# A change to a kernel

A Trainium2 kernel in raw Bass. Each change is traced through the code before it is run; then its result is given, and at the end why.

## The inputs

From the reference program:

~~~python
D_MODEL = 1024
BATCH = 1
SEQ = 256
DEPTH = 1
DEC_BATCH = 8
DEC_SEQ = 1
PAST_LEN = 1024
PAGE_SIZE = 128
SSM_EXPAND = 2
D_INNER = SSM_EXPAND * D_MODEL
SSM_HEAD_DIM = 64
SSM_HEADS = D_INNER // SSM_HEAD_DIM
SSM_GROUPS = 4
SSM_HEADS_PER_GROUP = SSM_HEADS // SSM_GROUPS
D_STATE = 128
CONV_WIDTH = 4
CONV_DIM = D_INNER + 2 * SSM_GROUPS * D_STATE
SSD_CHUNK = 128
ATTN_HEAD_DIM = 64
HEADS_PER_DIL_GROUP = 4
DIL_GROUPS = ((128, 1), (512, 4), (2048, 16))
N_ATTN_HEADS = HEADS_PER_DIL_GROUP * len(DIL_GROUPS)
ATTN_WIDTH = N_ATTN_HEADS * ATTN_HEAD_DIM
ATTN_OUT_WIDTH = HEADS_PER_DIL_GROUP * ATTN_HEAD_DIM
PROJ_SIZES = (D_INNER, CONV_DIM, SSM_HEADS, ATTN_WIDTH, ATTN_WIDTH, ATTN_WIDTH, D_MODEL, D_MODEL)
D_IN_PROJ = D_INNER + CONV_DIM + SSM_HEADS + 3 * ATTN_WIDTH + 2 * D_MODEL
N_EXPERTS = 32
TOP_K = 4
D_FF = D_MODEL
SWIGLU_LIMIT = 7.0
SWIGLU_ALPHA = 1.702
MOE_BLOCK = 128
ALPHA = (2.0 * DEPTH) ** 0.25
BETA = (8.0 * DEPTH) ** -0.25
~~~

The reference program's inputs, by name, type and shape:

~~~text
x_prompt: float32 [1, 256, 1024]
x_sample: float32 [8, 1, 1024]
state_ssm: float32 [1, 8, 32, 64, 128]
state_conv: float32 [1, 8, 3, 3072]
cache_kv_w128: float32 [1, 8, 128, 2, 4, 64]
cache_kv_w512: float32 [1, 8, 512, 2, 4, 64]
cache_kv_w2048: float32 [1, 8, 2048, 2, 4, 64]
w_in: float32 [1, 1024, 9504]
conv_w: float32 [1, 4, 3072]
conv_b: float32 [1, 3072]
dt_bias: float32 [1, 32]
a_log: float32 [1, 32]
d_skip: float32 [1, 32]
ssm_norm_g: float32 [1, 2048]
w_out_ssm: float32 [1, 2048, 1024]
w_out_attn: float32 [1, 256, 1024]
w_out: float32 [1, 1024, 1024]
ln1_g: float32 [1, 1024]
ln1_b: float32 [1, 1024]
w_router: float32 [1, 1024, 32]
b_router: float32 [1, 32]
w_gate_up: float32 [1, 32, 1024, 2048]
b_gate_up: float32 [1, 32, 2048]
w_down: float32 [1, 32, 1024, 1024]
b_down: float32 [1, 32, 1024]
ln2_g: float32 [1, 1024]
ln2_b: float32 [1, 1024]
~~~

## The kernel

This version passes the check below. Parts that the changes do not touch are left out, as marked.

~~~python
from contextlib import ExitStack
import numpy as np
import concourse.bass as bass
from concourse import mybir
F32 = mybir.dt.float32
F32R = mybir.dt.float32r
I32 = mybir.dt.int32
U32 = mybir.dt.uint32
ALU = mybir.AluOpType
ACT = mybir.ActivationFunctionType
X = mybir.AxisListType.X
P = 128
D = 1024
KT = D // P
TP, TS = 256, 8
T = TP + TS
INNER, HEADS, HP, NST, GROUPS = 2048, 32, 64, 128, 4
# ... lines 18 to 20 left out
ZT, XT, QT, GT = 16, 24, 18, 16
B0, C0, X0 = 0, 4, 8
Q0, K0, V0 = 0, 6, 12
Z_AT, Q_AT, G_AT = XT, XT + ZT, XT + ZT + QT
NT = 74
DT_COL = INNER + CONV_DIM
NH, DH, HG = 12, 64, 4
# ... lines 28 to 34 left out
NE, TOPK, FF = 32, 4, 1024
LIMIT, SW_ALPHA = 7.0, 1.702
BLK = 64
MAX_OV = 16
MAX_BLK = NE + MAX_OV
CH = 2048
RING = 5
# ... lines 42 to 44 left out
HSN = 2
# ... lines 46 to 48 left out
NQ, QW = 4, 32
def bc(ap, shape):
    return ap.broadcast_to(shape)
def build(nc, x_prompt, x_sample, state_ssm, state_conv, cache_kv_w128, cache_kv_w512, cache_kv_w2048, w_in,
# ... lines 53 to 61 left out
    def S(name):
        if name not in sems:
            sems[name] = keep.enter_context(nc.semaphore(name))
        return sems[name]
# ... lines 66 to 68 left out
        def then(self, ins):
            self.n = self.n + 1
            ins.then_inc(self.sem, 1)
            self.eng.wait_ge(self.sem, self.n)
    with keep:
        def sb(stack, name, shape, dt=F32):
            return stack.enter_context(nc.sbuf_tensor(name, shape, dt))
        psum = keep.enter_context(nc.psum_tensor("psum", [P, 8, 512], F32))
        bank = [psum[:, i, :] for i in range(8)]
        STAGES = {
            "act_stage": ("aln_done", "aw_done", "sexp_done", "sln_done", "sw_done", "gexp_done", "gmT_ready",
                          "ystd_ready", "ynorm_ready"),
            "pool_stage": ("ones_ready", "zero_ready", "ident_ready", "pj_clear", "ysum_ready", "ysamp_done"),
# ... lines 82 to 88 stand in the diff
            return S(next(s for s, names in STAGES.items() if name in names))
        def reached(name):
            s, names = next((s, names) for s, names in STAGES.items() if name in names)
            return S(s), names.index(name) + 1
        ident = sb(keep, "ident", [P, P])
        ones = sb(keep, "ones", [P, P])
        later = sb(keep, "later", [P, P])
# ... lines 96 to 99 left out
        with ExitStack() as raw:
            wraw = sb(raw, "wraw", [P, RING, CH])
# ... lines 102 to 112 left out
        def place(words, name, shape, dt=F32):
            with ExitStack() as spot:
                if words:
                    sb(spot, name + "_gap", [P, words])
                return sb(spot, name, shape, dt)
        SM, XB = 0, 912
        QK = XB + XT * T
        ZA = QK + QT * T
        SA = ZA + ZT * T
        XX = SA + 7680
        HA = XX + 2 * KT * T
        ARENA = HA + 9104
# ... lines 125 to 131 stand in the diff
        qkv = place(QK, "qkv", [P, QT, T])
        zz = place(ZA, "zz", [P, ZT, T])
# ... lines 134 to 145 left out
        dts = place(SA + 3072, "dts", [HEADS, 8, T])
        bgu_rows = place(SA + 5184, "bgu_rows", [NE, 2 * FF])
        gn_rows = place(SA + 7232, "gn_rows", [ZT, P])
        ctmp = place(HA + 4096, "ctmp", [P, 3, 2, T])
# ... lines 150 to 153 left out
        cbm = place(SA + 5376, "cbm", [P, 2, P])
        ctile = place(SA + 5632, "ctile", [P, HPG, P])
# ... lines 156 to 165 stand in the diff
        masks = place(XB + 3072, "masks", [P, 3, 3 * P])
        bias = place(XB + 4224, "bias", [P, 2, 3 * P])
# ... lines 168 to 172 left out
        pa = place(HA + 4096, "pa", [P, NH, 3 * P])
# ... lines 174 to 251 left out
        def raw_ready(eng, n):
            eng.wait_ge(S(f"raw_landed{n % RING}"), 16 * (n // RING + 1))
# ... lines 254 to 257 left out
        def half_of(ring, m):
            return ring[:, (m // 2) % RING, :].rearrange("p (k n) -> p k n", k=KT)[:, :, (m % 2) * P:(m % 2) * P + P]
        def high_of(m):
            return wh[:, m % HL, :].rearrange("p (k n) -> p k n", k=KT)
        def w_in_col(u):
# ... lines 263 to 267 left out
                return 256 * (u - 12)
            return DT_COL + HEADS + 256 * (u - 20)
# ... lines 270 to 275 stand in the diff
            return two.rearrange("p a n -> p (a n)")
        def moe_sem(m):
# ... lines 278 to 284 left out
        def _(sp):
            def load(n, dst, src):
                sp.dma_start(dst, src).then_inc(S(f"raw_landed{n % RING}"), 16)
            def move_cache(n):
                b, part = divmod(n, 6)
                gi, i, of = (2, part, 4) if part < 4 else (5 - part, 0, 1)
                w = DIL[gi][0]
                row = 2 * HG * DH
                words = (w - 1) * row // of
                src = caches[gi][0, b].rearrange("w t h e -> (w t h e)")[row + i * words:row + (i + 1) * words]
                dst = sample_kv[gi][0, b].rearrange("w t h e -> (w t h e)")[i * words:(i + 1) * words]
                sp.dma_start(dst.rearrange("(p c) -> p c", p=P), src.rearrange("(p c) -> p c", p=P)).then_inc(
                    S("copies_out"), 16)
            sp.dma_start(x_tok[:, 0:2, :], x_prompt[0].rearrange("(t p) d -> p t d", p=P)).then_inc(S("x_in"), 16)
            sp.dma_start(x_tok[0:TS, 2, :], x_sample.rearrange("b s d -> (b s) d")).then_inc(S("x_in"), 16)
            pieces = iter(range(6 * TS))
            def decay_in(it):
                gi, c = divmod(it, 2)
                if it >= 3:
                    sp.wait_ge(S("ssd_y"), it - 2)
# ... lines 305 to 325 stand in the diff
                    sp.wait_ge(S("a_out"), 16)
                if u in (9, 11, 13):
                    decay_in((u - 9) // 2)
                elif u >= 19 and u % 2 and u < 13 + 4 * GROUPS:
# ... lines 330 to 341 stand in the diff
                else:
                    sp.wait_ge(S("native_used"), i - RING + 1)
# ... lines 344 to 348 left out
                elif i == N_SSM:
# ... lines 350 to 361 left out
            for gi, (w, _) in enumerate(DIL):
                for kv in range(2):
# ... lines 364 to 367 left out
                    else:
                        sp.dma_start(prompt_kv[gi][0, 0, w - TP:w, kv].rearrange("(t p) h e -> p t (h e)", p=P),
                                     kvtok[:, :, f:f + 2, :].rearrange("p t f c -> p t (f c)")).then_inc(S("kv_out"), 16)
                    sp.dma_start(sample_kv[gi][0, :, w - 1, kv].rearrange("b h e -> b (h e)"),
# ... lines 372 to 377 stand in the diff
                    "e (p a) n -> p (e a n)", a=2)).then_inc(moe_sem(m), 16)
# ... lines 379 to 432 left out
        def _(pool):
            own = Chain(pool, "pool_chain")
            g = nc.gpsimd
            g.memset(ones[:, :], 1.0).then_inc(stage("ones_ready"), 1)
            g.memset(step64[:, :], float(BLK)).then_inc(S("pool_z"), 1)
            g.memset(zero[:, :], 0.0).then_inc(stage("zero_ready"), 1)
            g.memset(ident[:, :], 0.0).then_inc(S("pool_z"), 1)
            pool.wait_ge(S("pool_z"), 2)
            g.affine_select(out=ident[:, :], in_=ident[:, :], compare_op=ALU.not_equal, fill=1.0, base=0,
                            pattern=[[-1, P]], channel_multiplier=1).then_inc(stage("ident_ready"), 1)
            with nc.allow_non_contiguous_dma(reason="32 words"):
                g.dma_start(hcol[:, 0:1], dt_bias.rearrange("a h -> h a")).then_inc(S("cols_in"), 16)
                g.dma_start(hcol[:, 1:2], a_log.rearrange("a h -> h a")).then_inc(S("cols_in"), 16)
                g.dma_start(hcol[:, 3:4], d_skip.rearrange("a h -> h a")).then_inc(S("cols_in"), 16)
            own.then(g.memset(later[:, :], 1.0))
            g.affine_select(out=later[:, :], in_=later[:, :], compare_op=ALU.is_ge, fill=0.0, base=0,
# ... lines 449 to 476 stand in the diff
            pool.wait_ge(S("pssm_out"), 16 * GROUPS)
# ... lines 478 to 488 left out
            for gi, (w, _) in enumerate(DIL):
                if w > TP:
                    dst = prompt_kv[gi][0, 0, 0:w - TP].rearrange("(p a) t h e -> p a (t h e)", p=P)
                    g.dma_start(dst, bc(zero[:, :].unsqueeze(1), [P, (w - TP) // P, 512])).then_inc(
# ... lines 493 to 495 left out
            g.tensor_tensor(strict[:, :], later[:, :], ident[:, :], ALU.subtract).then_inc(S("ecol_ready"), 1)
# ... lines 497 to 535 left out
            rows_ = x1[0:TS, 2, :]
            pool.wait_ge(S("ysamp_ready"), 3)
            pool.wait_ge(S("ln2_in"), 32)
            g.tensor_tensor(rows_, yjunk[:, :], ysamp[:, :], ALU.add).then_inc(stage("ysum_ready"), 1)
            pool.wait_ge(*reached("ynorm_ready"))
            own.then(g.tensor_tensor(rows_, rows_, lnp[0:TS, 0, :], ALU.mult))
            g.tensor_tensor(rows_, rows_, lnp[0:TS, 1, :], ALU.add).then_inc(stage("ysamp_done"), 1)
# ... lines 543 to 545 left out
        def _(act):
# ... lines 547 to 551 left out
            act.dma_start(wdt[:, :, :], w_in_v[:, :, DT_COL:DT_COL + HEADS]).then_inc(S("wdt_in"), 16)
            act.dma_start(bgu_rows[:, :], b_gate_up[0]).then_inc(S("rows_in"), 16)
            act.dma_start(gn_rows[:, :], ssm_norm_g[0].rearrange("(a b) -> a b", b=P)).then_inc(S("rows_in"), 16)
            act.wait_ge(*reached("params_psum"))
            for i in range(2):
                a.activation(cs[:, 12 * i:12 * i + 12, 0:29], bank[i][:, 0:12 * 32].rearrange(
                    "p (f c) -> p f c", c=32)[:, :, 0:29], ACT.Copy).then_inc(S("params_ready"), 1)
            a.activation(bgu[:, :, :], bank[2].rearrange("p (f e) -> p f e", e=NE), ACT.Copy).then_inc(
                S("params_ready"), 1)
            a.activation(gn[:, :], bank[3][:, 0:ZT], ACT.Copy).then_inc(S("params_ready"), 1)
# ... lines 562 to 577 stand in the diff
                if m < XT:
                    u, k = divmod(m, 2)
                    act.wait_ge(S("params_ready"), 4)
                    if u >= 3:
                        act.wait_ge(S("conv_done"), u - 2)
                    w = cs[:, conv_tile(m), :]
                    a.activation(xbc[:, m, :], out, ACT.Copy)
                    a.activation(ctmp[:, u % 3, k, :], out, ACT.Identity, bias=w[:, 4:5], scale=w[:, 3:4]).then_inc(
                        S("bank_free"), 1)
                elif m < Q_AT:
                    a.activation(zz[:, m - Z_AT, :], out, ACT.Silu).then_inc(S("bank_free"), 1)
                elif m < G_AT:
                    a.activation(qkv[:, m - Q_AT, :], out, ACT.Copy).then_inc(S("bank_free"), 1)
                else:
                    a.activation(gates[:, m - G_AT, :], out, ACT.Sigmoid).then_inc(S("bank_free"), 1)
                if m + HL < NT:
                    high(m + HL)
            def conv_silu(u):
                act.wait_ge(S("ctmp_done"), u + 1)
                act.wait_ge(S("tail_psum"), u + 1)
                a.activation(xbc[:, 2 * u:2 * u + 2, :], ctmp[:, u % 3, :, :], ACT.Silu).then_inc(S("conv_done"), 1)
            def tails_out(half):
                act.wait_ge(S("tail_psum"), 6 * half + 6)
                if half == 0:
                    a.activation(tail[:, 16:24, :], psum[0:11, 3:5, :].rearrange("p b (f c) -> p (b f) c", c=P),
                                 ACT.Copy).then_inc(S("tail_ready"), 1)
                    a.activation(tail[:, 0:4, :], bank[5][0:11, :].rearrange("p (f c) -> p f c", c=P),
                                 ACT.Copy).then_inc(S("tail_ready"), 1)
                else:
                    a.activation(tail[:, 4:16, :], psum[0:11, 0:3, :].rearrange("p b (f c) -> p (b f) c", c=P),
                                 ACT.Copy).then_inc(S("tail_ready"), 1)
            for u in range(XT // 2):
                slot(2 * u)
                slot(2 * u + 1)
                if u == 0:
                    act.wait_ge(*reached("dt_abs"))
                    own.then(a.activation(dts[:, 1, :], dts[:, 1, :], ACT.Exp))
                    a.activation(dts[:, 1, :], dts[:, 1, :], ACT.Ln, bias=1.0).then_inc(S("dt_ln"), 1)
                    act.wait_ge(S("cols_in"), 48)
                    a.activation(hcol[:, 2:3], hcol[:, 1:2], ACT.Exp).then_inc(S("dt_ln"), 1)
                if u == 1:
                    act.wait_ge(*reached("acum_ready"))
                    a.activation(dts[:, 4, 0:TP], dts[:, 4, 0:TP], ACT.Exp, scale=-1.0).then_inc(S("dt_exp"), 1)
                    a.activation(hcol[:, 4:5], acum[:, 1, P - 1:P], ACT.Exp).then_inc(S("dt_exp"), 1)
                    a.activation(dts[:, 7, 8:16], dts[:, 3, TP:T], ACT.Exp).then_inc(S("dt_exp"), 1)
                    act.dma_start(a_scratch, acum[:, :, :].rearrange("h c l -> h (c l)")).then_inc(S("a_out"), 16)
                if u == 3:
# ... lines 625 to 632 stand in the diff
                if u == 7:
# ... lines 634 to 645 left out
            def ssd_prepare(it):
# ... lines 647 to 650 left out
                a.activation(btok[:, it % 2, :], bank[1][:, 0:P], ACT.Copy).then_inc(S("btok_ready"), 1)
# ... lines 652 to 663 left out
            def first_state(gi):
# ... lines 665 to 668 left out
                a.activation(s0[:, :], bank[5], ACT.Copy).then_inc(S("s0_ready"), 1)
            def state_out(gi):
                act.wait_ge(S("hturn_psum"), gi + 1)
                a.activation(hT[:, :], bank[5], ACT.Copy).then_inc(S("hout_ready"), 1)
                act.wait_ge(S("hout_ready"), gi + 1)
# ... lines 674 to 679 stand in the diff
                    act.wait_ge(S("conv_out"), 48)
                    act.wait_ge(S("conv_done"), 12)
# ... lines 682 to 685 left out
                if it + 1 < 2 * GROUPS:
# ... lines 687 to 691 left out
            act.wait_ge(S("ssd_y"), 2 * GROUPS)
            act.wait_ge(S("ssd_state"), 2 * GROUPS)
            slot(58)
# ... lines 695 to 701 stand in the diff
            slot(60)
# ... lines 703 to 713 left out
            for gi in range(GROUPS):
                act.wait_ge(S("var_ready"), gi + 1)
# ... lines 716 to 722 stand in the diff
                             ACT.Copy).then_inc(S("kvtok_ready"), 1)
            slot(70)
            slot(71)
            act.wait_ge(*reached("qkvs_psum"))
            act.wait_ge(S("pssm_out"), 16 * GROUPS)
            a.activation(qkvs[:, 0:16, :], psum[0:TS, 0:4, :].rearrange("p b (f c) -> p (b f) c", c=P),
                         ACT.Copy).then_inc(S("qkvs_ready"), 1)
            a.activation(qkvs[:, 16:18, :], bank[4][0:TS, 0:2 * P].rearrange("p (f c) -> p f c", c=P),
                         ACT.Copy).then_inc(S("qkvs_ready"), 1)
# ... lines 732 to 744 left out
            for i in range(HSN):
                act.wait_ge(S(f"hs_out{i}"), 16 * (TS // HSN))
            act.wait_ge(S("hs_read"), TS)
            load_keys(0)
            load_keys(1)
            act.wait_ge(S("tile_done"), NT)
# ... lines 751 to 851 left out
            a.activation(orow[:, :], bank[2], ACT.Copy).then_inc(S("orow_ready"), 1)
            rows_, s = x1[0:TS, 2, :], sums
            a.activation(yjunk[:, :], rows_, ACT.Copy, scale=ALPHA).then_inc(S("ysamp_ready"), 1)
            act.wait_ge(S("sums_done"), 1)
            for half in range(2):
                a.activation(ysamp[:, 512 * half:512 * half + 512], bank[7][QW * half:QW * half + TS, :],
                             ACT.Copy).then_inc(S("ysamp_ready"), 1)
# ... lines 859 to 868 left out
            a.activation(rows_, rows_, ACT.Identity, bias=s[:, 2:3], scale=s[:, 5:6]).then_inc(stage("ynorm_ready"), 1)
            act.wait_ge(*reached("ysamp_done"))
            act.dma_start(y_sample.rearrange("b s d -> (b s) d"), rows_).then_inc(S("ys_out"), 16)
            act.wait_ge(S("ys_out"), 16)
        @block.vector
        def _(dve):
            v = nc.vector
            own = Chain(dve, "dve_chain")
            for k in range(KT):
                dve.wait_ge(S("xh_done"), k + 1)
# ... lines 879 to 885 stand in the diff
            low(1)
# ... lines 887 to 889 left out
            low(2)
            low(3)
            dve.wait_ge(*reached("ones_ready"))
            dve.wait_ge(S("cols_in"), 48)
            dve.wait_ge(*reached("dt_raw"))
# ... lines 895 to 904 left out
            own.then(v.scalar_tensor_tensor(out=dts[:, 2, :], in0=dts[:, 0, :], scalar=0.0, in1=dts[:, 1, :],
                                            op0=ALU.max, op1=ALU.add))
            own.then(v.tensor_scalar(dts[:, 3, :], dts[:, 2, :], hcol[:, 2:3], -1.0, ALU.mult, ALU.mult))
            for c in range(2):
                own.then(v.tensor_tensor_scan(acum[:, c, :], ones[0:HEADS, :], dts[:, 3, c * P:(c + 1) * P], 0.0,
                                              ALU.mult, ALU.add))
            for c in range(2):
                last = v.tensor_scalar(dts[:, 4, c * P:(c + 1) * P], acum[:, c, :], acum[:, c, P - 1:P], None,
# ... lines 913 to 919 stand in the diff
                S("dt_ready"), 1)
            steps = Chain(dve, "conv_steps")
            def convolve(u):
                dve.wait_ge(S("bank_free"), 2 * u + 2)
# ... lines 924 to 934 left out
            for u in range(1, XT // 2):
                convolve(u - 1)
                low(2 * u + 4)
                low(2 * u + 5)
            convolve(11)
            low(28)
            low(29)
# ... lines 942 to 949 stand in the diff
                gi, c = divmod(it, 2)
                heads = slice(gi * HPG, (gi + 1) * HPG)
# ... lines 952 to 954 left out
                x = bank[0].rearrange("p (h e) -> p h e", e=HP)
                v.tensor_tensor(xdt[:, it % 2, :].rearrange("p (h e) -> p h e", e=HP), x,
                                per_head(dtok[:, c, heads], HP), ALU.mult)
# ... lines 958 to 964 stand in the diff
                    S("scores_ready"), 1)
            def ssd_finish(it):
                gi, c = divmod(it, 2)
                cols = slice(c * P, (c + 1) * P)
# ... lines 969 to 975 stand in the diff
                    dve.wait_ge(S("s0_ready"), gi + 1)
                    if gi:
                        dve.wait_ge(S("pssm_out"), 16 * gi)
                    h = hT[:, :].rearrange("p (h e) -> p h e", e=HP)
                    own.then(v.tensor_tensor(h, s0[:, :].rearrange("p (h e) -> p h e", e=HP),
# ... lines 981 to 1033 stand in the diff
                low(m)
            for gi in range(GROUPS):
# ... lines 1036 to 1038 left out
            for gi in range(GROUPS):
# ... lines 1040 to 1104 left out
            def query_times_keys(b):
# ... lines 1106 to 1108 left out
                at = 2 * (b % 2)
# ... lines 1110 to 1142 left out
            for gi in range(3):
                n = keys[gi]
                part = ss[:, gi * HG:(gi + 1) * HG, 0:n]
                at = bank[4][QW:QW + TS, 0:256] if gi == 2 else bank[4 + gi][0:TS, :]
# ... lines 1147 to 1191 left out
            def scaled_rows(t, nth, done):
                r = P if t < 2 else TS
                st = lnst[0:r, t, :]
                for half in range(2):
                    cols = slice(512 * half, 512 * half + 512)
                    xs_ = x1[0:r, t, cols]
# ... lines 1198 to 1201 left out
                for half in range(2):
                    cols = slice(512 * half, 512 * half + 512)
                    xs_ = x1[0:r, t, cols]
# ... lines 1205 to 1359 left out
        def _(pe):
# ... lines 1361 to 1371 left out
            tr(bank[3][:, 0:ZT], gn_rows[:, :], ident[0:ZT, 0:ZT]).then_inc(stage("params_psum"), 1)
            pe.wait_ge(S("x_in"), 32)
            for k in range(KT):
                if k == 4:
                    pe.wait_ge(S("params_ready"), 4)
                for t in range(3):
                    r = P if t < 2 else TS
                    last = tr(bank[(k + 4) % 8][:, t * P:t * P + r], x_tok[0:r, t, k * P:(k + 1) * P], ident[0:r, 0:r])
# ... lines 1380 to 1389 stand in the diff
                    mm(out, hi[:, k, :], xl[:, k, :], start=False, stop=False)
                    last = mm(out, lo[:, k, :], xh[:, k, :], start=False, stop=(k == KT - 1))
                last.then_inc(S("tile_done"), 1)
            def unit(u):
                project(2 * u)
# ... lines 1395 to 1408 stand in the diff
                mm(out, wdt_h[:, k, :], xl[:, k, :], start=False, stop=False)
                last = mm(out, wdt_l[:, k, :], xh[:, k, :], start=False, stop=(k == KT - 1))
            last.then_inc(stage("dt_raw"), 1)
            unit(1)
# ... lines 1413 to 1428 stand in the diff
                unit(u)
                conv_tails(u - 1)
            def ssd_prepare(it):
                gi, c = divmod(it, 2)
                cols = slice(c * P, (c + 1) * P)
# ... lines 1434 to 1439 left out
                pe.wait_ge(S("conv_done"), 6 + 2 * gi)
# ... lines 1441 to 1443 left out
                mm(bank[1][:, P:2 * P], xbc[:, B0 + gi, cols], xbc[:, C0 + gi, cols], start=True, stop=True).then_inc(
                    S("ssd_prep"), 1)
            def ssd_finish(it):
# ... lines 1447 to 1456 left out
                for h in range(HPG):
                    q, f = h % 2, h // 2
                    out = bank[4][q * HP:(q + 1) * HP, f * P:(f + 1) * P]
                    last = mm(out, xdt[:, it % 2, h * HP:(h + 1) * HP], acb[:, it % 3, h, :], start=True, stop=(c == 0))
                    if c == 1:
                        last = mm(out, s0[:, h * HP:(h + 1) * HP], ctile[:, h, :], start=False, stop=True)
                last.then_inc(S("ssd_y"), 1)
                mm(bank[5], btok[:, it % 2, :], xw[:, it % 2, :], start=True, stop=True).then_inc(S("ssd_state"), 1)
            def turn_state(gi):
                pe.wait_ge(S("hT_ready"), gi + 1)
# ... lines 1467 to 1492 stand in the diff
                    turn_state(it // 2 - 1)
# ... lines 1494 to 1500 stand in the diff
            def square_sums(gi):
                pe.wait_ge(S("ysq_sum"), gi + 1)
                mm(bank[gi][:, 0:T], ones[:, :], ysq[:, gi % 2, 0, :], start=True, stop=True).then_inc(S("ss_psum"), 1)
            unit(32)
            pe.wait_ge(S("hs_read"), TS)
# ... lines 1506 to 1511 left out
            pe.wait_ge(S("var_ready"), GROUPS)
            pe.wait_ge(S("hout_ready"), GROUPS)
# ... lines 1514 to 1522 left out
            last.then_inc(stage("qkvs_psum"), 1)
            def scores(h):
# ... lines 1525 to 1528 left out
                rows_ = slice(DH * (h % 2), DH * (h % 2) + DH)
# ... lines 1530 to 1562 left out
            def weights_times_v(m):
                hg, gi = divmod(m, 3)
                pe.wait_ge(S("pT_ready"), m + 1)
                rows_ = slice(DH * (hg % 2), DH * (hg % 2) + DH)
# ... lines 1567 to 1573 left out
            def query_spread(b):
                if b >= 2:
                    pe.wait_ge(S("qk_made"), b - 1)
                one = bc(ident[0:TS, b:b + 1], [TS, P])
                q = qkvs[:, 0:6, :].rearrange("b f c -> b (f c)")
                at = 2 * (b % 2)
# ... lines 1580 to 1596 left out
            for n in range(NH + 1):
                if n == 4:
                    pe.wait_ge(S("qk_done"), TS)
                    pe.wait_ge(S("score_read"), NH)
                    for h in range(NH):
                        gi, hg = divmod(h, HG)
                        k = keys[gi]
                        at = bank[4][QW:QW + TS, hg * k:hg * k + k] if gi == 2 else bank[4 + gi][0:TS, hg * k:hg * k + k]
# ... lines 1605 to 1659 left out
            def turn_rows(t, ks):
                r = P if t < 2 else TS
                for k in ks:
                    at = (bank[6 + k // 4][:, (k % 4) * P:(k % 4 + 1) * P], bank[k // 4][:, (k % 4) * P:(k % 4 + 1) * P],
# ... lines 1664 to 1681 left out
            def logits_part(t, i):
                at = bank[2] if t == 1 else bank[4]
# ... lines 1684 to 1688 left out
            def logits_sum(t):
                at = (bank[5][:, P:P + NE], bank[3][:, 0:NE], bank[5][0:TS, P + NE:P + 2 * NE])[t]
# ... lines 1691 to 1777 left out
            def combine(b, final):
# ... lines 1779 to 1781 left out
                for t in range(2):
                    for half in range(2):
                        rows_ = slice(BLK * half, BLK * half + BLK)
# ... lines 1785 to 1834 left out
~~~

## The check

Each version is built for the chip and then run in the instruction-level simulator with its race detector on. The run must end, and the outputs must be finite and agree with the reference within bounds. A version can fail by a data race, a semaphore race, a deadlock, NaN or inf, wrong values, a read of memory that it has not written, or a refusal by the build. The simulator fills memory that was never written with NaN and refuses most reads of bytes that still belong to an earlier tile. The race detector takes semaphore waits and drains, with what follows from them, as order. Queue order serves between TensorE's matmuls and transposes, except in the row-tile case below; on another engine it does not order a compute instruction's write after an earlier compute instruction's read, whatever the distance. It also counts as data races, when nothing orders them, two engines on one PSUM bank and 32-partition quadrant, reads included; two matmuls from different row tiles of one tiling mode into one bank and quadrant; and two Pool instructions in which different Q7 cores both read or both write the same 16 partitions, the cores being counted from each operand's start partition. A wait on an engine's compute instruction covers its earlier compute instructions. Most reads of SBUF or PSUM bytes last written under another tensor's name are refused, padding included.

## Change 1, to the kernel above

~~~diff
--- before.py
+++ after.py
@@ -82,7 +82,7 @@
             "dve_stage": ("dt_abs", "acum_ready", "ys_done", "norm_done", "adiff_ready", "coef_ready",
                           "sarg_ready", "ssum_ready", "sdiff_ready", "sp_ready", "selfo_ready", "gdiff_ready",
                            "slot_ready", "gm_ready", "table_ready", "yrstd_ready"),
-            "pe_stage": ("params_psum", "dt_raw", "dt_psum", "qkvs_psum", "sturn_psum", "pj_psum", "so_psum",
+            "pe_stage": ("params_psum", "dt_raw", "dt_psum", "bcrow_psum", "qkvs_psum", "sturn_psum", "pj_psum", "so_psum",
                           "lpart0_psum", "logits0_psum", "lpart1_psum", "logits1_psum", "rank_psum", "gmT_psum"),
         }
         def stage(name):
@@ -125,7 +125,8 @@
         acum = place(SM, "acum", [HEADS, 2, P])
         hcol = place(SM + 256, "hcol", [HEADS, 8])
         dtok = place(SM + 264, "dtok", [P, 6, HEADS])
-        feat = place(SM + 456, "feat", [P, ZT, 17])
+        feat = place(SM + 456, "feat", [P, 32])
+        head4 = place(SM + 488, "head4", [HEADS, HEADS, 4])
         gn = place(SM + 864, "gn", [P, ZT])
         dec1 = place(SM + 880, "dec1", [P, HEADS])
         xbc = place(XB, "xbc", [P, XT, T])
@@ -156,10 +157,13 @@
         s0 = place(SA + 6656, "s0", [P, 512])
         hT = place(SA + 7168, "hT", [P, 512])
         hs = place(HA, "hs", [P, HSN, ZT, P])
-        sprod = place(HA + 4096, "sprod", [P, 2, ZT, P])
-        xdts = place(HA + 8192, "xdts", [P, ZT, TS])
-        xskip = place(HA + 8320, "xskip", [P, ZT, TS])
-        ysum = place(HA + 8448, "ysum", [P, ZT, TS])
+        sprod = place(HA + 4096, "sprod", [P, ZT, P])
+        xT = place(HA + 6144, "xT", [P, KT, T])
+        xdts = place(HA + 8256, "xdts", [P, ZT, TS])
+        xskip = place(HA + 8384, "xskip", [P, ZT, TS])
+        ysum = place(HA + 8512, "ysum", [P, ZT, TS])
+        ysf = place(HA + 8640, "ysf", [P, ZT, TS])
+        bcrow = place(HA + 8768, "bcrow", [P, 2 * P])
         ysq = place(HA + 4096, "ysq", [P, 2, 4, T])
         rstd = place(HA + 6208, "rstd", [P, GROUPS, T])
         kvtok = place(XB, "kvtok", [P, 2, 12, P])
@@ -270,6 +274,12 @@
         def conv_tile(f):
             return 16 + f if f < X0 else f - X0
         a_scratch = nc.dram_tensor("a_scratch", (HEADS, TP), F32, kind="Internal").ap()
+        x_scratch = nc.dram_tensor("x_scratch", (ZT, P, TS), F32, kind="Internal").ap()
+        y_scratch = nc.dram_tensor("y_scratch", (ZT, P, TS), F32, kind="Internal").ap()
+        def plain(m):
+            return 26 <= m < 58 and m % 2 == 1
+        def split_tiles(m):
+            return sum(not plain(i) for i in range(m + 1))
         def moe_slot(m):
             at = m % SLOTS
             two = (whm[:, 0:2, :], wmh[:, 0:2, :], wmh[:, 2:4, :], wmx[:, :, :], wnat[:, 0:2, :], wnat[:, 2:4, :])[at]
@@ -305,21 +315,25 @@
                 src = a_scratch[gi * HPG:(gi + 1) * HPG, c * P:(c + 1) * P].unsqueeze(0).broadcast_to([P, HPG, P])
                 sp.dma_start(acb[:, it % 3, :, :], src).then_inc(S(f"acb_in{it % 3}"), 16)
             def state_dram(t, b):
-                return t[0, b].rearrange("(i q) p n -> (q p) i n", q=2)
+                return t[0, b].rearrange("h (q p) n -> (h q) (p n)", q=4)
+            def by_feature(t):
+                return t.rearrange("f p b -> p f b")
+            def by_head(t):
+                return t.rearrange("f (s l) b -> (f s) (l b)", l=16)
             def state_in(b):
                 if b >= HSN:
                     sp.wait_ge(S("hs_read"), b - HSN + 1)
                     sp.wait_ge(S(f"hs_out{b % HSN}"), 16 * (b // HSN))
-                sp.dma_start(hs[:, b % HSN, :, :], state_dram(state_ssm, b)).then_inc(S(f"hs_in{b % HSN}"), 16)
+                sp.dma_start(hs[:, b % HSN, :, :].rearrange("p l n -> p (l n)"), state_dram(state_ssm, b)).then_inc(S(f"hs_in{b % HSN}"), 16)
             def state_back(b):
                 sp.wait_ge(S("hnew_ready"), b + 1)
-                sp.dma_start(state_dram(sample_ssm, b), hs[:, b % HSN, :, :]).then_inc(S(f"hs_out{b % HSN}"), 16)
+                sp.dma_start(state_dram(sample_ssm, b), hs[:, b % HSN, :, :].rearrange("p l n -> p (l n)")).then_inc(S(f"hs_out{b % HSN}"), 16)
             sp.wait_ge(S("rows_in"), 80)
             sp.wait_ge(S("x_in"), 32)
             for u in range(N_PROJ):
                 if u >= RING:
                     sp.wait_ge(S("tile_done"), 2 * (u - RING) + 2)
-                    if u > 7:
+                    if 5 < u < 17 or u > 33 or (u >= 18 and u % 2 == 0):
                         move_cache(next(pieces))
                 load(u, wraw[:, u % RING, :].rearrange("p (k n) -> p k n", k=KT), w_in_v[:, :, w_in_col(u):w_in_col(u) + 256])
                 if u == 9:
@@ -330,12 +344,23 @@
                     decay_in((u - 13) // 2)
                 if u in (10, 14):
                     state_in((u - 10) // 4)
-                elif u >= 20 and u % 2 == 0 and u < 18 + 4 * GROUPS:
-                    state_back((u - 20) // 2)
-                elif u >= 21 and u % 2 and u < 19 + 2 * (TS - 1):
-                    state_in((u - 17) // 2)
-                elif u == 34:
-                    state_back(TS - 1)
+                elif u == 17:
+                    with nc.allow_non_contiguous_dma(reason="eight tokens"):
+                        sp.wait_ge(S("conv_done"), 12)
+                        sp.dma_start(by_feature(x_scratch), xbc[:, X0:X0 + ZT, TP:T]).then_inc(S("xs_out"), 16)
+                        sp.wait_ge(S("xs_out"), 16)
+                        sp.dma_start(xdts[:, :, :].rearrange("p l b -> p (l b)"), by_head(x_scratch)).then_inc(S("xs_in"), 16)
+                elif u >= 19 and u % 2:
+                    if u < 19 + 2 * TS:
+                        state_back((u - 19) // 2)
+                    if u == 17 + 2 * TS:
+                        with nc.allow_non_contiguous_dma(reason="eight tokens"):
+                            sp.wait_ge(S("hs_read"), TS)
+                            sp.dma_start(by_head(y_scratch), ysum[:, :, :].rearrange("p l b -> p (l b)")).then_inc(S("ysc_out"), 16)
+                            sp.wait_ge(S("ysc_out"), 16)
+                            sp.dma_start(ysf[:, :, :], by_feature(y_scratch)).then_inc(S("ysc_in"), 16)
+                elif u >= 20 and u < 20 + 2 * (TS - HSN):
+                    state_in((u - 16) // 2)
             def native(i):
                 if i < RING:
                     sp.wait_ge(S("tile_done"), 2 * (N_PROJ - RING + i) + 2)
@@ -372,6 +397,7 @@
                                  qkvs[:, 6 + f:8 + f, :].rearrange("b f c -> b (f c)")).then_inc(S("kv_out"), 16)
             for i in range(RING, N_SSM + N_ATT + N_OUT):
                 native(i)
+                move_cache(next(pieces))
                 move_cache(next(pieces))
             def gate_up(m, e, j):
                 sp.dma_start(moe_slot(m), wgu[bass.ds(e, 1), j * 256:(j + 1) * 256, :].rearrange(
@@ -449,28 +475,19 @@
                             pattern=[[1, P]], channel_multiplier=-1).then_inc(S("consts_ready"), 1)
             g.iota(iota64[:, :], [[1, BLK]], base=1, channel_multiplier=0,
                    allow_small_or_imprecise_dtypes=True).then_inc(S("consts_ready"), 1)
-            def new_state(b):
-                pool.wait_ge(S("dtok_ready"), 3)
-                pool.wait_ge(S(f"hs_in{b % HSN}"), 16 * (b // HSN + 1))
-                h = hs[:, b % HSN, :, :]
-                own.then(g.tensor_tensor(h, h, bc(feat[:, :, 8 + b:9 + b], [P, ZT, P]), ALU.mult))
-                pool.wait_ge(S("bx_ready"), b + 1)
-                g.tensor_tensor(h, h, sprod[:, b % 2, :, :], ALU.add).then_inc(S("hnew_ready"), 1)
             def c_tile(gi):
                 pool.wait_ge(S("cexp_done"), gi + 1)
                 ct = xbc[:, C0 + gi, P:2 * P].unsqueeze(1)
                 g.tensor_tensor(ctile[:, :, :], ctile[:, :, :], bc(ct, [P, HPG, P]), ALU.mult).then_inc(
                     S("ctile_ready"), 1)
-            for it in range(2 * GROUPS):
-                if it % 2 == 0:
-                    c_tile(it // 2)
-                new_state(it)
+            for gi in range(GROUPS):
+                c_tile(gi)
             for gi in range(GROUPS):
                 pool.wait_ge(S("ysq_ready"), gi + 1)
                 sq = ysq[:, gi % 2, :, :]
                 own.then(g.tensor_tensor(sq[:, 0:2, :], sq[:, 0:2, :], sq[:, 2:4, :], ALU.add))
                 g.tensor_tensor(sq[:, 0, :], sq[:, 0, :], sq[:, 1, :], ALU.add).then_inc(S("ysq_sum"), 1)
-            pool.wait_ge(S("yz_ready"), GROUPS)
+            pool.wait_ge(S("yz_ready"), GROUPS + 1)
             for blk, base in enumerate((0, P, 0)):
                 g.iota(reli[:, blk * P:(blk + 1) * P], [[-1, P]], base=base,
                        channel_multiplier=1).then_inc(S("rel_ready"), 1)
@@ -562,16 +579,25 @@
             for k in range(KT):
                 act.wait_ge(S("xT_psum"), k + 1)
                 a.activation(xh[:, k, :], bank[(k + 4) % 8][:, 0:T], ACT.Copy).then_inc(S("xh_done"), 1)
+            def whole(k):
+                a.activation(xT[:, k, :], bank[(k + 4) % 8][:, 0:T], ACT.Copy).then_inc(S("xT_done"), 1)
             def high(m):
+                if plain(m):
+                    return
                 raw_ready(act, m // 2)
                 if m >= HL:
                     act.wait_ge(S("tile_done"), m - HL + 1)
                 a.activation(high_of(m), half_of(wraw, m), ACT.Copy).then_inc(S("high_done"), 1)
+            whole(2)
+            whole(3)
             for m in range(HL):
                 high(m)
                 if m == 1:
+                    whole(0)
                     act.wait_ge(S("wdt_in"), 16)
                     a.activation(wdt_h[:, :, :], wdt[:, :, :], ACT.Copy).then_inc(S("wdt_high"), 1)
+            for k in (7, 4, 5, 6, 1):
+                whole(k)
             def slot(m):
                 act.wait_ge(S("tile_done"), m + 1)
                 out = bank[6 + m % 2][:, 0:T]
@@ -625,8 +651,7 @@
                     act.wait_ge(*reached("dt_psum"))
                     a.activation(dtok[:, :, :], bank[0][:, 0:6 * HEADS].rearrange("p (a h) -> p a h", a=6),
                                  ACT.Copy).then_inc(S("dtok_ready"), 1)
-                    a.activation(feat[:, :, :], bank[1][:, 0:ZT * 17].rearrange("p (a h) -> p a h", a=ZT),
-                                 ACT.Copy).then_inc(S("dtok_ready"), 1)
+                    a.activation(feat[:, :], bank[1][:, 0:32], ACT.Copy).then_inc(S("dtok_ready"), 1)
                     a.activation(dec1[:, :], bank[2][:, 0:HEADS], ACT.Copy).then_inc(S("dtok_ready"), 1)
                 if u >= 2:
                     conv_silu(u - 2)
@@ -674,6 +699,8 @@
                 act.dma_start(prompt_ssm[0, 0, gi * HPG:(gi + 1) * HPG].rearrange("(i q) p n -> (q p) i n", q=2),
                               hT[:, :].rearrange("p (i n) -> p i n", n=P)).then_inc(S("pssm_out"), 16)
             ssd_prepare(0)
+            act.wait_ge(*reached("bcrow_psum"))
+            a.activation(bcrow[:, :], bank[3][:, 0:2 * P], ACT.Copy).then_inc(S("bcrow_ready"), 1)
             for it in range(2 * GROUPS):
                 m = 26 + 4 * it
                 if it == 3:
@@ -695,7 +722,7 @@
             slot(59)
             state_out(GROUPS - 1)
             def squares(gi):
-                act.wait_ge(S("yz_ready"), gi + 1)
+                act.wait_ge(S("yz_ready"), (3, 3, 4, 5)[gi])
                 if gi >= 2:
                     act.wait_ge(S("ss_psum"), gi - 1)
                 a.activation(ysq[:, gi % 2, :, :], zz[:, 4 * gi:4 * gi + 4, :], ACT.Square).then_inc(S("ysq_ready"), 1)
@@ -716,7 +743,7 @@
                 a.activation(rstd[:, gi, :], rstd[:, gi, :], ACT.Sqrt).then_inc(S("std_done"), 1)
             slot(68)
             slot(69)
-            act.wait_ge(S("yz_ready"), GROUPS)
+            act.wait_ge(S("yz_ready"), GROUPS + 1)
             for t in range(2):
                 act.wait_ge(S("kv_psum"), t + 1)
                 a.activation(kvtok[:, t, :, :], psum[:, 3 * t:3 * t + 3, :].rearrange("p b (f c) -> p (b f) c", c=P),
@@ -879,7 +906,9 @@
                 v.tensor_tensor(xl[:, k, :], bank[(k + 4) % 8][:, 0:T], xh[:, k, :].bitcast(F32), ALU.subtract).then_inc(
                     S("xl_done"), 1)
             def low(m):
-                dve.wait_ge(S("high_done"), m + 1)
+                if plain(m):
+                    return
+                dve.wait_ge(S("high_done"), split_tiles(m))
                 v.tensor_tensor(half_of(wlow, m), half_of(wraw, m), high_of(m).bitcast(F32), ALU.subtract).then_inc(
                     S("low_done"), 1)
             low(0)
@@ -913,7 +942,10 @@
                                        ALU.subtract)
             last.then_inc(stage("acum_ready"), 1)
             v.tensor_copy(dts[:, 7, 0:8], dts[:, 2, TP:T]).then_inc(S("dt_ready"), 1)
-            v.tensor_copy(dts[:, 7, 16:17], hcol[:, 3:4]).then_inc(S("dt_ready"), 1)
+            v.tensor_scalar(dts[:, 6, HEADS:2 * HEADS], ident[0:HEADS, 0:HEADS], hcol[:, 3:4], None, ALU.mult).then_inc(
+                S("dt_ready"), 1)
+            v.tensor_copy(head4[:, :, :], bc(ident[0:HEADS, 0:HEADS].unsqueeze(2), [HEADS, HEADS, 4])).then_inc(
+                S("dt_ready"), 1)
             dve.wait_ge(S("dt_exp"), 3)
             v.tensor_tensor(dts[:, 5, 0:TP], dts[:, 4, 0:TP], dts[:, 2, 0:TP], ALU.mult).then_inc(S("dt_ready"), 1)
             v.tensor_scalar(dts[:, 6, 0:HEADS], ident[0:HEADS, 0:HEADS], hcol[:, 4:5], None, ALU.mult).then_inc(
@@ -942,8 +974,7 @@
             dve.wait_ge(S("dtok_ready"), 3)
             dve.wait_ge(S("conv_done"), 12)
             xs_ = xbc[:, X0:X0 + ZT, TP:T]
-            v.tensor_tensor(xdts[:, :, :], xs_, feat[:, :, 0:TS], ALU.mult)
-            own.then(v.tensor_tensor(xskip[:, :, :], xs_, bc(feat[:, :, 16:17], [P, ZT, TS]), ALU.mult))
+            v.tensor_tensor(xskip[:, :, :], xs_, bc(feat[:, 16:32].unsqueeze(2), [P, ZT, TS]), ALU.mult)
             def per_head(ap, n):
                 return bc(ap.unsqueeze(2), [P, HPG, n])
             def ssd_prepare(it):
@@ -958,7 +989,9 @@
                 v.tensor_tensor(xw[:, it % 2, :].rearrange("p (h e) -> p h e", e=HP), x,
                                 per_head(dtok[:, 4 + c, heads], HP), ALU.mult)
                 dve.wait_ge(S("btok_ready"), it + 1)
-                own.then(v.tensor_tensor(cbm[:, it % 2, :], bank[1][:, P:2 * P], later[:, :], ALU.mult))
+                v.tensor_tensor(cbm[:, it % 2, :], bank[1][:, P:2 * P], later[:, :], ALU.mult).then_inc(S("cbm_ready"), 1)
+            def ssd_scores(it):
+                dve.wait_ge(S("cbm_ready"), it + 1)
                 dve.wait_ge(S("lexp_done"), it + 1)
                 lm = acb[:, it % 3, :, :]
                 v.tensor_tensor(lm, lm, bc(cbm[:, it % 2, :].unsqueeze(1), [P, HPG, P]), ALU.mult).then_inc(
@@ -969,7 +1002,7 @@
                 dve.wait_ge(S("ssd_y"), it + 1)
                 for f in range(4):
                     x = xbc[:, X0 + 4 * gi + f, cols]
-                    last = v.scalar_tensor_tensor(out=x, in0=x, scalar=feat[:, 4 * gi + f, 16:17],
+                    last = v.scalar_tensor_tensor(out=x, in0=x, scalar=feat[:, 16 + 4 * gi + f:17 + 4 * gi + f],
                                                   in1=bank[4][:, f * P:(f + 1) * P], op0=ALU.mult, op1=ALU.add)
                 last.then_inc(S("y_done"), 1)
                 if c == 1:
@@ -981,53 +1014,60 @@
                                              per_head(dec1[:, gi * HPG:(gi + 1) * HPG], HP), ALU.mult))
                     dve.wait_ge(S("ssd_state"), it + 1)
                     v.tensor_tensor(hT[:, :], hT[:, :], bank[5], ALU.add).then_inc(S("hT_ready"), 1)
-            def spread(bk):
-                return bc(bank[bk].rearrange("p (g n) -> p g n", n=P).unsqueeze(2), [P, GROUPS, 4, P])
-            def grouped(ap):
-                return ap.rearrange("p (g f) n -> p g f n", g=GROUPS)
-            def times_b(b):
-                dve.wait_ge(S("b_psum"), b + 1)
-                if b >= 2:
-                    dve.wait_ge(S("hs_read"), b - 1)
-                v.tensor_tensor(grouped(sprod[:, b % 2, :, :]), spread(2),
-                                bc(grouped(xdts[:, :, b:b + 1]), [P, GROUPS, 4, P]), ALU.mult).then_inc(
-                    S("bx_ready"), 1)
-            def times_c(b):
+            def all_rows(b, at):
+                return bc(bank[2 + b % 2][:, at:at + P].unsqueeze(1), [P, ZT, P])
+            def new_state(b):
+                dve.wait_ge(S("bc_psum"), b + 1)
+                if b == 0:
+                    dve.wait_ge(S("xs_in"), 16)
+                    own.then(v.tensor_tensor(xdts[:, :, :], xdts[:, :, :], bc(feat[:, 0:TS].unsqueeze(1), [P, ZT, TS]),
+                                             ALU.mult))
+                else:
+                    dve.wait_ge(S("hs_read"), b)
+                own.then(v.tensor_tensor(sprod[:, :, :], all_rows(b, 0), bc(xdts[:, :, b:b + 1], [P, ZT, P]), ALU.mult))
+                dve.wait_ge(S(f"hs_in{b % HSN}"), 16 * (b // HSN + 1))
+                h = hs[:, b % HSN, :, :]
+                v.scalar_tensor_tensor(out=h, in0=h, scalar=feat[:, 8 + b:9 + b], in1=sprod[:, :, :], op0=ALU.mult,
+                                       op1=ALU.add).then_inc(S("hnew_ready"), 1)
+            def read_state(b):
                 dve.wait_ge(S("hnew_ready"), b + 1)
-                dve.wait_ge(S("c_psum"), b + 1)
-                v.tensor_tensor(grouped(sprod[:, b % 2, :, :]), grouped(hs[:, b % HSN, :, :]), spread(3),
-                                ALU.mult).then_inc(S("hc_done"), 1)
-                dve.wait_ge(S("hc_done"), b + 1)
-                v.tensor_reduce(ysum[:, :, b:b + 1], sprod[:, b % 2, :, :], X, ALU.add).then_inc(S("hs_read"), 1)
+                own.then(v.tensor_tensor(sprod[:, :, :], hs[:, b % HSN, :, :], all_rows(b, P), ALU.mult))
+                v.tensor_reduce(ysum[:, :, b:b + 1], sprod[:, :, :], X, ALU.add).then_inc(S("hs_read"), 1)
             ssd_prepare(0)
+            ssd_scores(0)
             for it in range(2 * GROUPS):
                 m = 30 + 4 * it
-                low(m)
                 if it:
                     ssd_finish(it - 1)
+                low(m)
                 low(m + 1)
-                times_b(it)
                 if it:
-                    times_c(it - 1)
-                low(m + 2)
+                    new_state(it)
                 if it + 1 < 2 * GROUPS:
                     ssd_prepare(it + 1)
+                low(m + 2)
                 low(m + 3)
+                if it == 0:
+                    ssd_scores(1)
+                    new_state(0)
+                read_state(it)
+                if it and it + 1 < 2 * GROUPS:
+                    ssd_scores(it + 1)
             low(62)
             ssd_finish(2 * GROUPS - 1)
             low(63)
-            times_c(TS - 1)
-            dve.wait_ge(S("hs_read"), TS)
-            v.tensor_tensor(xs_, ysum[:, :, :], xskip[:, :, :], ALU.add).then_inc(stage("ys_done"), 1)
-            dve.wait_ge(*reached("ys_done"))
             dve.wait_ge(S("y_done"), 2 * GROUPS)
+            dve.wait_ge(S("bank_free"), Q_AT)
             for i in range(ZT // 2):
-                if i == 0:
-                    dve.wait_ge(S("bank_free"), Q_AT)
+                if i == 4:
+                    dve.wait_ge(S("ysc_in"), 16)
+                    v.tensor_tensor(xs_, ysf[:, :, :], xskip[:, :, :], ALU.add).then_inc(stage("ys_done"), 1)
+                    dve.wait_ge(*reached("ys_done"))
+                    v.tensor_tensor(zz[:, :, TP:T], zz[:, :, TP:T], xs_, ALU.mult).then_inc(S("yz_ready"), 1)
                 if i in (2, 5):
                     low(64 + i // 5)
-                z = zz[:, 2 * i:2 * i + 2, :]
-                last = v.tensor_tensor(z, z, xbc[:, X0 + 2 * i:X0 + 2 * i + 2, :], ALU.mult)
+                z = zz[:, 2 * i:2 * i + 2, 0:TP]
+                last = v.tensor_tensor(z, z, xbc[:, X0 + 2 * i:X0 + 2 * i + 2, 0:TP], ALU.mult)
                 if i % 2:
                     last.then_inc(S("yz_ready"), 1)
             for m in range(66, 69):
@@ -1380,10 +1420,17 @@
                 last.then_inc(S("xT_psum"), 1)
             pe.wait_ge(S("xl_done"), KT)
             def project(m):
-                pe.wait_ge(S("low_done"), m + 1)
                 if m >= 2:
                     pe.wait_ge(S("bank_free"), m - 1)
                 out = bank[6 + m % 2][:, 0:T]
+                if plain(m):
+                    raw_ready(pe, m // 2)
+                    w = half_of(wraw, m)
+                    for k in range(KT):
+                        last = mm(out, w[:, k, :], xT[:, k, :], start=(k == 0), stop=(k == KT - 1))
+                    last.then_inc(S("tile_done"), 1)
+                    return
+                pe.wait_ge(S("low_done"), split_tiles(m))
                 hi, lo = high_of(m), half_of(wlow, m)
                 for k in range(KT):
                     mm(out, hi[:, k, :], xh[:, k, :], start=(k == 0), stop=False)
@@ -1395,14 +1442,18 @@
                 project(2 * u + 1)
             def conv_tails(u):
                 pe.wait_ge(S("bank_free"), 2 * u + 2)
+                if u == 0:
+                    pe.wait_ge(S("xT_done"), KT)
                 if u == 6:
                     pe.wait_ge(S("dtok_ready"), 3)
                 for f in (2 * u, 2 * u + 1):
                     at = bank[3 + f // 4] if f < 12 else bank[f // 4 - 3]
                     last = tr(at[0:11, (f % 4) * P:(f % 4 + 1) * P], xbc[:, f, T - 11:T], ident[:, :])
                 last.then_inc(S("tail_psum"), 1)
+            pe.wait_ge(S("xT_done"), 2)
             unit(0)
             pe.wait_ge(S("wdt_low"), 1)
+            pe.wait_ge(S("xT_done"), 3)
             for k in range(KT):
                 out = bank[4][0:HEADS, 0:T]
                 mm(out, wdt_h[:, k, :], xh[:, k, :], start=(k == 0), stop=False)
@@ -1413,16 +1464,16 @@
             conv_tails(0)
             unit(2)
             pe.wait_ge(*reached("ones_ready"))
-            pe.wait_ge(S("dt_ready"), 4)
+            pe.wait_ge(S("dt_ready"), 5)
             for a_, k in enumerate((2, 3, 5)):
                 for c in range(2):
                     src = acum[:, c, :] if k == 3 else dts[:, k, c * P:(c + 1) * P]
                     o = (2 * a_ + c) * HEADS
                     tr(bank[0][:, o:o + HEADS], src, ident[0:HEADS, 0:HEADS])
-            for f in range(ZT):
-                for q in range(2):
-                    mm(bank[1][q * HP:(q + 1) * HP, 17 * f:17 * f + 17],
-                       bc(ident[0:HEADS, 2 * f + q:2 * f + q + 1], [HEADS, HP]), dts[:, 7, 0:17], start=True, stop=True)
+            mm(bank[1][:, 0:16], head4[:, :, :].rearrange("h a q -> h (a q)"), dts[:, 7, 0:16], start=True, stop=True)
+            for q in range(2):
+                mm(bank[1][q * HP:(q + 1) * HP, 16:32], ones[0:HEADS, 0:HP],
+                   dts[:, 6, HEADS:2 * HEADS].rearrange("h (f q) -> h q f", q=2)[:, q, :], start=True, stop=True)
             mm(bank[2][:, 0:HEADS], ones[0:HEADS, :], dts[:, 6, 0:HEADS], start=True, stop=True).then_inc(stage("dt_psum"), 1)
             conv_tails(1)
             for u in range(3, XT // 2 + 1):
@@ -1467,26 +1518,31 @@
                 for f in range(4):
                     last = tr(bank[5][:, f * P:(f + 1) * P], hT[:, f * P:(f + 1) * P], ident[:, :])
                 last.then_inc(S("hturn_psum"), 1)
-            def b_spread(b):
-                if b:
-                    pe.wait_ge(S("bx_ready"), b)
+            def bc_rows():
                 for gi in range(GROUPS):
-                    last = mm(bank[2][:, gi * P:(gi + 1) * P], bc(xbc[:, B0 + gi, TP + b:TP + b + 1], [P, P]),
-                              ident[:, :], start=True, stop=True)
-                last.then_inc(S("b_psum"), 1)
-            def c_spread(b):
-                if b:
-                    pe.wait_ge(S("hc_done"), b)
+                    for i, at in enumerate((B0, C0)):
+                        last = mm(bank[3][QW * gi:QW * gi + QW, i * P:(i + 1) * P], xbc[:, at + gi, T - QW:T], ident[:, :],
+                                  start=True, stop=True)
+                last.then_inc(stage("bcrow_psum"), 1)
+            def bc_spread(b):
+                if b == 0:
+                    pe.wait_ge(S("bcrow_ready"), 1)
+                elif b >= 2:
+                    pe.wait_ge(S("hs_read"), b - 1)
                 for gi in range(GROUPS):
-                    last = mm(bank[3][:, gi * P:(gi + 1) * P], bc(xbc[:, C0 + gi, TP + b:TP + b + 1], [P, P]),
-                              ident[:, :], start=True, stop=True)
-                last.then_inc(S("c_psum"), 1)
+                    rows_ = slice(QW * gi, QW * gi + QW)
+                    one = QW * gi + QW - TS + b
+                    last = mm(bank[2 + b % 2][rows_, 0:2 * P], bc(ident[rows_, one:one + 1], [QW, QW]), bcrow[rows_, :],
+                              start=True, stop=True)
+                last.then_inc(S("bc_psum"), 1)
             ssd_prepare(0)
+            bc_rows()
             for it in range(2 * GROUPS):
                 unit(13 + 2 * it)
-                b_spread(it)
-                if it:
-                    c_spread(it - 1)
+                if it == 0:
+                    bc_spread(0)
+                if it + 1 < TS:
+                    bc_spread(it + 1)
                 if it + 1 < 2 * GROUPS:
                     ssd_prepare(it + 1)
                 if it >= 2 and it % 2 == 0:
@@ -1494,7 +1550,6 @@
                 unit(14 + 2 * it)
                 ssd_finish(it)
             unit(29)
-            c_spread(TS - 1)
             turn_state(GROUPS - 1)
             unit(30)
             unit(31)
~~~

### Trace

1. The hunks in order.
 - Stage list: "bcrow_psum" is inserted in `pe_stage`.
 - Arena: `feat` shrinks to [P, 32]; `head4` is new; `sprod` is halved; `xT`, `ysf` and `bcrow` are new; `xdts`, `xskip` and `ysum` move.
 - Helpers: `x_scratch`, `y_scratch`, `plain`, `split_tiles`.
 - SP: state DMAs take 128 rows of (head, quarter); the state schedule changes; scratch round trips use `xs_out`, `xs_in`, `ysc_out`, `ysc_in`; cache pieces are respaced.
 - Pool: `new_state` leaves; the yz wait rises.
 - ACT: `whole(k)` copies banks to `xT` and counts `xT_done`; `high` skips plain tiles; `bcrow` copy; `squares` thresholds.
 - DVE: `low` skips plain tiles; `dt_ready` gets a fifth increment; the state update moves here; `ssd_scores` is split off; the yz loop is split.
 - PE: plain tiles run from raw weights; `xT_done` waits; new feature matmuls; `bc_rows` and `bc_spread` in banks 2 and 3.

2. Arena in words from HA. `hs` is 2*16*128 = 4096, `sprod` 4096..6144, `xT` 8*264 = 2112 to 8256, then `xdts` 8384, `xskip` 8512, `ysum` 8640, `ysf` 8768, `bcrow` 9024. The region holds 9104. `ctmp` (1584 words) ends at 5680, below `xT`. `ysq` ends at 6208 and overlaps `xT`'s first 64 words, but only after the plain tiles (last is m = 57). `head4` takes SM+488..616, inside the old `feat`, which ended at 728. Unprinted placements cannot be compared.

3. Feature matmul. `head4[h, a, q]` is `ident[h, a]`, so output row 4a+q receives `dts[a, 7, 0:16]`: dt in 0:8, decay in 8:16. This matches "h (q p) n -> (h q) (p n)". Columns 16:32 sum `ident * d_skip` over heads, giving head 2f+q at column f on half q, as `xbc` is laid out. `dt_ready` increments are copy, scalar, copy, product, scalar = 5, and PE waits for 5.

4. ACT's new copies. The loop is
 `act.wait_ge(S("xT_psum"), k + 1)`
 `a.activation(xh[:, k, :], bank[(k + 4) % 8][:, 0:T], ACT.Copy).then_inc(S("xh_done"), 1)`,
 then `whole(2)` and `whole(3)` run `a.activation(xT[:, k, :], bank[(k + 4) % 8][:, 0:T], ACT.Copy)`. For k = 2 this reads bank 6 on all 128 partitions; for k = 3, bank 7.
 DVE also reads these banks: `v.tensor_tensor(xl[:, k, :], bank[(k + 4) % 8][:, 0:T], xh[:, k, :]...)` after `dve.wait_ge(S("xh_done"), k + 1)`. Is DVE's read of bank 6 ordered with ACT's second read of it?

5. First trip: xh(0) reads bank 4, `xh_done` = 1, and xl(0) may read bank 4. At k = 2, `xh_done` = 3 releases xl(2) on bank 6. Last trip: ACT waits only for `xT_psum` = 8, makes `xh_done` = 8, and goes to `whole(2)`. `whole` has no wait. An order from xl(2) to `whole(2)` would need ACT to wait on `xl_done` or on something behind it. PE's transposes use eight different banks and wait at k == 4 only for `params_ready`, which ACT makes. `pe.wait_ge(S("xl_done"), KT)` comes after the last `xT_psum`, so `xT_psum` carries nothing of DVE's.
 The other direction fails too: xl(2) waits for `xh_done` 3, and `xT_done` is not among DVE's waits there. Neither access precedes the other by any wait.

6. The later copies. `high(0)` and `high(1)` wait on `raw_landed` DMAs; SP's early loads wait for `rows_in` and `x_in`, not DVE. `whole(0)` on bank 4 follows with `wdt_in`, again nothing from DVE. By contrast m >= HL waits `tile_done`, which comes after `xl_done`, but that is after the first copies. So at least banks 6, 7 and 4 have ACT and DVE reads without order. The Trainium skill's PSUM page says ScalarE and VectorE reading one bank and quadrant at once raise PSUM_COLLISION, read against read included, with wrong data likely; it asks for a semaphore guard by bank. The check counts this pair as a data race.

7. PE's reuse of the banks. `pe.wait_ge(S("xT_done"), 2)` covers banks 6 and 7 before unit(0); 3 covers bank 4 before the dt projection; KT covers bank 3 before `conv_tails(0)`. The order 2, 3, 0, then 7, 4, 5, 6, 1 agrees. These close PE against ACT only.

8. Plain tiles. m odd in 27..57. `low` waits `split_tiles(m)`: at m = 28 it counts 0..26 and 28 = 28, as ACT's `high_done` does. PE waits on `raw_ready` for m // 2, and SP reloads after `tile_done`. Both operands are float32. The counts agree.

9. Spread of B and C. `bc_rows` takes the last 32 columns, so token b stands at row 32gi+24+b, which `one` picks. Each `bc_spread` matmul uses row tile gi and output quadrant gi, so two row tiles do not meet in one quadrant. b = 0 and b = 1 follow `bcrow_ready`; b >= 2 waits `hs_read` b-1, the last read of that bank two states before. Whether `bc_rows` follows every tail read of bank 3 rests partly on left-out lines.

10. State on DVE. `new_state(0)` waits `bc_psum` 1 and `xs_in`; `sprod` passes through `own.then`; `scalar_tensor_tensor` is followed by `hnew_ready`, which `read_state` waits for. SP: `state_back(0)` at u = 19, `state_in(2)` at u = 20 after `hs_read` 1 and `hs_out0` 16; `state_back(7)` at u = 33, then the y round trip after `hs_read` 8. No cycle appears.

11. `yz_ready` order: i = 1 gives 1, i = 3 gives 2, the sample columns 3, i = 5 gives 4, i = 7 gives 5. `squares` waits (3, 3, 4, 5), covering tiles 0-7, 0-7, 8-11 and 12-15 with the sample part.

12. Weighing. Layouts and counts hold where printed. The fault found is at the very start: ACT's `whole` copies, `whole(2)`, `whole(3)` and `whole(0)` among them, read banks that DVE's `xl` reads, with no wait between them in either direction. It does not depend on data, and a detector that takes only waits as order should report it on any schedule. The forecast is a data race on a PSUM bank; the remaining doubt is whether the detector needs the two reads to overlap in time.

Verdict before the run: it fails with a data race (chance of passing: 14 in 100).

### Result

The version failed with a data race.

~~~text
PsumBankConflict: PSUM bank conflict (core 0): Activation READ(psum) and the earlier DVE READ(psum) both use PSUM bank 6, partitions 0-31, and nothing orders them: the earlier instruction is DVE instruction #3 and engine Activation is only synchronized with DVE instructions through #0.
Prior Instruction I-1574 : DVE TensorTensor wait:S[xh_done]>=3 out=[dt.float32r@xl_set+528:[[2112, 128], [1, 264]]] in=[dt.float32@psum_set+3072:[[4096, 128], [1, 264]], dt.float32@xh_set+528:[[2112, 128], [1, 264]]] op=AluOpType.subtract  update:S[xl_done]++1
Current Instruction I-719 : ACT Activation out=[dt.float32@xT_set+528:[[2112, 128], [1, 264]]] in=[dt.float32@psum_set+3072:[[4096, 128], [1, 264]], 0, 1, 0] func=ActivationFunctionType.Copy  update:S[xT_done]++1
~~~

## Trying a fix

Steps 4 to 6 found this fault. Activation I-719 is `whole(2)`, reading bank 6; the earlier DVE I-1574 is `xl`'s subtract at k = 2. Activation is synchronized only through DVE #0, the prior is #3. `whole` lacks a wait on `xl_done`; placing it there covers all eight banks.

~~~diff
--- before.py
+++ after.py
@@ -581,4 +581,5 @@
                 a.activation(xh[:, k, :], bank[(k + 4) % 8][:, 0:T], ACT.Copy).then_inc(S("xh_done"), 1)
             def whole(k):
+                act.wait_ge(S("xl_done"), k + 1)
                 a.activation(xT[:, k, :], bank[(k + 4) % 8][:, 0:T], ACT.Copy).then_inc(S("xT_done"), 1)
             def high(m):
~~~

DVE raises `xl_done` once per k in order, so count k + 1 puts `xl`'s read of bank (k + 4) % 8 before ACT's second read. No cycle arises: every `xh` copy precedes `whole(2)`, and `xl` needs nothing later from ACT. PE's reuse stays behind `xT_done`. No space or count changes. The doubt is a second fault hidden behind this early stop, likely in the reordered state update or banks 2 and 3, where some lines are left out. Chance of passing: 77 in 100.

The patched version passed the check.

The pass bears out the cause: the patched version was not run on a chip, but the check finds the two reads ordered. The patch cures the fault, since each `whole(k)` now follows `xl(k)`, and keeps the whole change. It gives up the overlap of ACT's copy of a bank with DVE's subtract on it. The second fault that the forecast feared, a guess resting partly on left-out lines, did not show.

## Why change 1 failed

The deciding rule comes from the statement of the check: two engines on one PSUM bank and 32-partition quadrant need order, reads included. Before the change the printed loop had one ACT read per bank, and DVE's read followed it through `xh_done`.

On a chip, the Trainium skill's page on PSUM says, such reads mostly return wrong data if they overlap in time; whether these did was not run.

The trace in hindsight. The cause was reached. Steps 4 and 5 decided it, and both hold. Step 6 carried it to banks 7 and 4; no run tested those alone, and the wait in `whole` guards all eight copies.

The result settles step 12's doubt: the report rests on missing order, not on measured overlap. Steps 2 and 9 left placements and tail reads of bank 3 to unprinted lines; the patched version passed with only the wait added, so the check found nothing there.

To carry over. When a change adds an access to a PSUM bank, a second read included, look for waits that order it, in one direction or the other, with every access by another engine to the same bank and 32-partition quadrant, because a read against a read there also needs order.
